# A change to a kernel

A Trainium2 kernel in Tile for eight cores. Each change is traced through the code before it is run; then its result is given, and at the end why.

## The inputs

From the reference program:

~~~python
D_MODEL = 1024
BATCH = 1
SEQ = 1024
DEPTH = 1
CHUNK = 64
N_HEADS_SB = 8
HEAD_DIM_SB = 64
D_SB = N_HEADS_SB * HEAD_DIM_SB
N_GROUPS_SGU = 8
GROUP_DIM_SGU = 64
D_SGU = N_GROUPS_SGU * GROUP_DIM_SGU
SGU_CHUNK = 128
Q_BLOCK = 128
EPS = 1e-6
IN_WIDTHS = (D_SB, D_SB, D_SB, D_SB, D_SGU, D_SGU, D_SGU, D_MODEL, D_MODEL)
D_IN = 4 * D_SB + 3 * D_SGU + 2 * D_MODEL
kernel_name = 'stickbreak_sgu_gated_hybrid'
_drawn_inputs = setup_float32
def setup_float32(seed: int = 0) -> dict:
    key = jax.random.key(0)
    ks = jax.random.split(key, 13)
    f32 = jnp.float32
    x = jax.random.normal(ks[0], (BATCH, SEQ, D_MODEL), f32)
    norm_g = 1.0 + 0.1 * jax.random.normal(ks[1], (DEPTH, D_MODEL), f32)
    w_in = jax.random.normal(ks[2], (DEPTH, D_MODEL, D_IN), f32) * D_MODEL ** -0.5
    sgu_ln_g = 1.0 + 0.1 * jax.random.normal(ks[3], (DEPTH, N_GROUPS_SGU, GROUP_DIM_SGU), f32)
    sgu_ln_b = 0.1 * jax.random.normal(ks[4], (DEPTH, N_GROUPS_SGU, GROUP_DIM_SGU), f32)
    w_spatial = jax.random.normal(ks[5], (DEPTH, N_GROUPS_SGU, SGU_CHUNK, SGU_CHUNK), f32) * SGU_CHUNK ** -0.5
    b_spatial = 1.0 + 0.1 * jax.random.normal(ks[6], (DEPTH, N_GROUPS_SGU, SGU_CHUNK), f32)
    w_up_a = jax.random.normal(ks[7], (DEPTH, D_SB, D_MODEL), f32) * D_SB ** -0.5
    w_up_b = jax.random.normal(ks[8], (DEPTH, D_SGU, D_MODEL), f32) * D_SGU ** -0.5
    w_out = jax.random.normal(ks[9], (DEPTH, D_MODEL, D_MODEL), f32) * D_MODEL ** -0.5
    final_norm_g = 1.0 + 0.1 * jax.random.normal(ks[10], (D_MODEL,), f32)
    return {'x': x, 'norm_g': norm_g, 'w_in': w_in, 'sgu_ln_g': sgu_ln_g, 'sgu_ln_b': sgu_ln_b,
            'w_spatial': w_spatial, 'b_spatial': b_spatial, 'w_up_a': w_up_a, 'w_up_b': w_up_b,
            'w_out': w_out, 'final_norm_g': final_norm_g}
def setup_float32(seed=0):
    import zlib
    import numpy as np
    out = dict(_drawn_inputs(seed))
    spreads = {}
    factors = {'sgu_ln_g': 3.47, 'sgu_ln_b': 3.425, 'b_spatial': 2.735}
    for name, (base, spread) in spreads.items():
        noise = np.random.default_rng([zlib.crc32(name.encode()), seed]).standard_normal(out[name].shape)
        drawn = base * np.exp(spread * noise) if base else spread * noise
        out[name] = __import__('jax').numpy.asarray(drawn.astype(out[name].dtype))
    for name, factor in factors.items():
        out[name] = (out[name] * factor).astype(out[name].dtype)
    return out
def setup_inputs():
    return {k: jnp.asarray(v).astype(jnp.bfloat16) for k, v in setup_float32(0).items()}
~~~

## The kernel

This version passes the check below.

~~~python
from concourse import mybir
import concourse.bass as bass
from concourse.libnrt import PhysicalAddress, get_dma_mask_from_physical
from concourse.replica_groups import logical_to_physical_core_id
BF = mybir.dt.bfloat16
F32 = mybir.dt.float32
ACT = mybir.ActivationFunctionType
ALU = mybir.AluOpType
ENG = mybir.EngineType
EPS = 1e-6
def input_shard_spec():
    return {}
def kernel(tc, ins, outs):
    nc = tc.nc
    x, w_in = ins["x"][0], ins["w_in"][0]
    out = outs[0][0]
    mult, add = ALU.mult, ALU.add
    pid = nc.partition_id()
    def after(inst, dep, why):
        tc.add_manual_dep(inst.ins, dep.ins.name, mybir.DependencyInfo(mybir.DependencyClass.Sync, mybir.DependencyReason.DATA), reason=why)
    with (
        tc.sbuf_pool(name="cst", bufs=1) as cst,
        tc.sbuf_pool(name="big", bufs=1) as big,
        tc.sbuf_pool(name="wk", bufs=2) as wk,
        tc.psum_pool(name="psA", bufs=3) as psA,
        tc.psum_pool(name="psG", bufs=1) as psG,
    ):
        hTo = big.tile([128, 2, 4, 128], BF, name="hTo")
        hTall = big.tile([128, 2, 8, 4, 128], BF, name="hTall")
        hTh = [hTall[:, h] for h in range(2)]
        yb = big.tile([128, 8, 64], BF, name="yb")
        yb_r = big.tile([128, 8, 64], BF, name="yb_r")
        ya = [big.tile([128, 4, 64], BF, name=f"ya{c}") for c in range(2)]
        ya_r = [big.tile([64, 8, 64], BF, name=f"ya_r{c}") for c in range(2)]
        fin = [big.tile([128, 512], BF, name=f"fin{c}") for c in range(2)]
        fin_all = hTall[:].rearrange("p h r k o -> p (h r k o)").rearrange("p (s d) -> p s d", s=8)
        with tc.collective(
            replica_groups=[list(range(8))],
            shared_outs=[hTall[:], yb_r[:], ya_r[0][:], ya_r[1][:]],
            sems=7,
        ) as cc, tc.manual_schedule(engines={ENG.PE, ENG.Activation, ENG.DVE, ENG.Pool, ENG.SP}):
            xa = big.tile([128, 1024], BF, name="xa")
            nc.sync.dma_start(out=xa[:], in_=x[bass.ds(pid * 128, 128), :])
            xo = big.tile([128, 1024], BF, name="xo")
            xr = x.rearrange("(m s a) d -> s m a d", m=8, s=8)
            gbc = cst.tile([128, 1024], BF, name="gbc")
            nc.scalar.dma_start(out=gbc[:], in_=ins["norm_g"][0:1, :].to_broadcast([128, 1024]))
            nc.sync.dma_start(out=xo[:], in_=xr[bass.ds(pid, 1)].rearrange("o m a d -> (o m) a d"))
            epst = cst.tile([128, 1], F32, name="epst")
            nc.gpsimd.memset(epst[:], EPS)
            ident = cst.tile([128, 128], BF, name="ident")
            nc.gpsimd.memset(ident[:], 1.0)
            nc.gpsimd.affine_select(out=ident[:], in_=ident[:], compare_op=ALU.is_equal, fill=0.0, base=0, pattern=[[-1, 128]], channel_multiplier=1)
            wg = big.tile([128, 8, 2048], BF, name="wg")
            wg_src = w_in[:, 3584:5632].rearrange("(k p) c -> p k c", p=128)
            for k in range(0, 8, 4):
                nc.sync.dma_start(out=wg[:, k:k + 4, 0:512], in_=wg_src[:, k:k + 4, 0:512])
            wqk = big.tile([128, 8, 2, 64], BF, name="wqk")
            wn = big.tile([128, 8, 5, 64], BF, name="wn")
            def load_seg(eng, dst, seg):
                eng.dma_start(out=dst, in_=w_in[:, bass.ds(pid * 64 + seg * 512, 64)].rearrange("(k p) c -> p k c", p=128))
            load_seg(nc.sync, wqk[:, :, 0, :], 0)
            load_seg(nc.sync, wqk[:, :, 1, :], 1)
            phalf = cst.tile([128, 8], F32, name="phalf")
            nc.gpsimd.memset(phalf[:], -0.5)
            negtri = cst.tile([128, 128], BF, name="negtri")
            nc.gpsimd.memset(negtri[:], -1.0)
            nc.gpsimd.affine_select(out=negtri[:], in_=negtri[:], compare_op=ALU.is_ge, fill=0.0, base=0, pattern=[[-1, 128]], channel_multiplier=1)
            negones = cst.tile([128, 128], BF, name="negones")
            nc.gpsimd.memset(negones[:], -1.0)
            mneg = cst.tile([128, 128], BF, name="mneg")
            nc.gpsimd.memset(mneg[:], 0.0)
            nc.gpsimd.affine_select(out=mneg[:], in_=mneg[:], compare_op=ALU.is_gt, fill=-30000.0, base=0, pattern=[[1, 128]], channel_multiplier=-1)
            m01 = cst.tile([128, 128], BF, name="m01")
            nc.gpsimd.memset(m01[:], 1.0)
            nc.gpsimd.affine_select(out=m01[:], in_=m01[:], compare_op=ALU.is_gt, fill=0.0, base=0, pattern=[[1, 128]], channel_multiplier=-1)
            pairm = cst.tile([128, 128], F32, name="pairm")
            nc.gpsimd.memset(pairm[:], 0.0)
            for base in (0, 64, -64):
                nc.gpsimd.affine_select(out=pairm[:], in_=pairm[:], compare_op=ALU.not_equal, fill=1.0, base=base, pattern=[[-1, 128]], channel_multiplier=1)
            def norm_t(src, dst):
                junk = wk.tile([128, 1024], BF, name="junk")
                ss = wk.tile([128, 1], F32, name="ss")
                rs = wk.tile([128, 1], F32, name="rs")
                nc.scalar.activation(junk[:], src[:], ACT.Square, accum_out=ss[:])
                nc.scalar.activation(ss[:], ss[:], ACT.Sqrt, scale=1.0 / 1024, bias=epst[:])
                xg = wk.tile([128, 1024], BF, name="xg")
                nc.vector.tensor_mul(xg[:], src[:], gbc[:])
                nc.vector.reciprocal(rs[:], ss[:])
                xs = wk.tile([128, 1024], BF, name="xs")
                for h in range(2):
                    nc.vector.tensor_scalar(xs[:, h * 512:(h + 1) * 512], xg[:, h * 512:(h + 1) * 512], rs[:], None, mult)
                for h in range(2):
                    pt = psA.tile([128, 4, 128], BF, name="pt", tag="A")
                    for k in range(4):
                        nc.tensor.transpose(pt[:, k, :], xs[:, (h * 4 + k) * 128:(h * 4 + k + 1) * 128], ident[:])
                    if h == 0:
                        nc.vector.tensor_copy(dst[:, h], pt[:])
                    else:
                        nc.scalar.activation(dst[:, h], pt[:], ACT.Copy)
            hTa = big.tile([128, 2, 4, 128], BF, name="hTa")
            norm_t(xa, hTa)
            ag = []
            for h in range(2):
                cc.remote_dma_broadcast_einops(hTh[h].rearrange("p r k o -> p r (k o)"), hTa[:, h].rearrange("p k o -> p (k o)"), remote_sem=cc.sems[h], repeat="R p f -> S p R f")
                ag.append(cc.triggers[-1])
            norm_t(xo, hTo)
            cc.wait_inc(cc.sems[0], 16, acquire=[hTh[0]])
            cc.wait_inc(cc.sems[1], 16, acquire=[hTh[1]])
            for s in range(5):
                load_seg(nc.gpsimd, wn[:, :, s, :], s + 2)
            lngb = cst.tile([128, 64], BF, name="lngb")
            lnbb = cst.tile([128, 64], BF, name="lnbb")
            wsp = cst.tile([128, 128], BF, name="wsp")
            bsp = cst.tile([128, 1], BF, name="bsp")
            d = nc.sync.dma_start(out=wsp[:], in_=ins["w_spatial"][0, bass.ds(pid, 1)].rearrange("o t s -> (o t) s"))
            after(d, ag[1], "weights behind the gather")
            nc.sync.dma_start(out=lngb[:], in_=ins["sgu_ln_g"][0, bass.ds(pid, 1), :].to_broadcast([128, 64]))
            nc.sync.dma_start(out=lnbb[:], in_=ins["sgu_ln_b"][0, bass.ds(pid, 1), :].to_broadcast([128, 64]))
            nc.sync.dma_start(out=bsp[:], in_=ins["b_spatial"][0, bass.ds(pid, 1)].rearrange("o t -> t o"))
            for q in range(1, 4):
                for k in range(0, 8, 4):
                    nc.sync.dma_start(out=wg[:, k:k + 4, q * 512:(q + 1) * 512], in_=wg_src[:, k:k + 4, q * 512:(q + 1) * 512])
            wub = big.tile([128, 4, 1024], BF, name="wub")
            wua = big.tile([128, 4, 1024], BF, name="wua")
            wo = big.tile([128, 8, 1024], BF, name="wo")
            nc.sync.dma_start(out=wub[:], in_=ins["w_up_b"][0].rearrange("(k p) d -> p k d", p=128))
            nc.sync.dma_start(out=wua[:], in_=ins["w_up_a"][0].rearrange("(k p) d -> p k d", p=128))
            nc.sync.dma_start(out=wo[:], in_=ins["w_out"][0].rearrange("(k p) d -> p k d", p=128))
            xo2 = big.tile([128, 2, 512], BF, name="xo2")
            fg = cst.tile([128, 512], BF, name="fg")
            xc = x.rearrange("(c n s a) (h e) -> c h s n a e", c=2, n=4, s=8, h=2)
            for h in range(2):
                for c in range(2):
                    nc.sync.dma_start(out=xo2[h * 64:(h + 1) * 64, c, :], in_=xc[c, h, bass.ds(pid, 1)].rearrange("o n a e -> (o n) a e"))
                nc.sync.dma_start(out=fg[h * 64:(h + 1) * 64, :], in_=ins["final_norm_g"].rearrange("(h d) -> h d", h=2)[h:h + 1, :].to_broadcast([64, 512]))
            tg = big.tile([128, 16, 128], BF, name="tg")
            graw = big.tile([128, 4, 128], F32, name="graw")
            def gates_mm(q):
                pg = psA.tile([128, 4, 128], F32, name="pg", tag="A")
                for i in range(4):
                    m = q * 4 + i
                    for k in range(8):
                        nc.tensor.matmul(pg[:, i, :], wg[:, k, m * 128:(m + 1) * 128], hTo[:, k // 4, k % 4, :], start=(k == 0), stop=(k == 7))
                return pg
            pg = gates_mm(0)
            nc.vector.tensor_copy(graw[:], pg[:])
            qT = big.tile([64, 1024], BF, name="qT")
            kT = big.tile([64, 1024], BF, name="kT")
            pq = [psA.tile([128, 512], F32, name=f"pq{c}", tag="A") for c in range(2)]
            for h in range(2):
                for c in (1, 0):
                    for k in range(4):
                        rhs = hTh[h][:, c * 4:(c + 1) * 4, k, :]
                        nc.tensor.matmul(pq[c][:], wqk[:, h * 4 + k].rearrange("p a c -> p (a c)"), rhs, start=(h == 0 and k == 0), stop=(h == 1 and k == 3))
            for c in (1, 0):
                cs = slice(c * 512, (c + 1) * 512)
                nc.scalar.activation(qT[:, cs], pq[c][0:64, :], ACT.Copy, scale=0.125)
                nc.vector.tensor_copy(kT[:, cs], pq[c][64:128, :])
            raw = big.tile([128, 8, 5, 64], BF, name="raw")
            def nat_block(b):
                pn = psA.tile([128, 320], F32, name="pn", tag="A")
                for k in range(8):
                    nc.tensor.matmul(pn[:], hTh[k // 4][:, b, k % 4, :], wn[:, k].rearrange("p a c -> p (a c)"), start=(k == 0), stop=(k == 7))
                nc.vector.tensor_copy(raw[:, b].rearrange("p a c -> p (a c)"), pn[:])
            groups = [
                [(1, 4, 0), (1, 5, 512), (1, 7, 896)],
                [(0, 0, 0), (0, 1, 512), (0, 3, 896)],
                [(1, 6, 0), (0, 2, 256)],
                [(1, 0, 0), (1, 1, 512)],
                [(1, 2, 0), (1, 3, 512)],
            ]
            gw = [1024, 1024, 512, 1024, 1024]
            gtag = ["g0", "g1", "g2", "g0", "g1"]
            where = {(c, j): (g, off) for g, gr in enumerate(groups) for c, j, off in gr}
            SP = [big.tile([128, gw[g]], BF, name=f"SP{g}") for g in range(5)]
            W = [big.tile([128, gw[g]], BF, name=f"W{g}") for g in range(5)]
            PS = {}
            def tstart(c, j):
                return max(j * 128, c * 512)
            def cols(t, c, j, b0, b1):
                g, off = where[(c, j)]
                o = off - tstart(c, j)
                return t[g][:, o + b0 * 128:o + b1 * 128]
            def phase1(g):
                ps = psG.tile([128, gw[g]], F32, name=f"ps{g}", tag=gtag[g])
                PS[g] = ps
                for c, j, off in groups[g]:
                    t0, t1 = tstart(c, j), (c + 1) * 512
                    nc.tensor.matmul(ps[:, off:off + t1 - t0], kT[:, j * 128:(j + 1) * 128], qT[:, t0:t1], start=(off % 512 == 0), stop=False, skip_group_check=True)
                nc.scalar.activation(SP[g][:], ps[:], ACT.Softplus)
            def masks(g):
                for c, j, off in groups[g]:
                    if j * 128 >= c * 512:
                        sl = SP[g][:, off:off + 128]
                        nc.vector.tensor_mul(sl, sl, m01[:])
            R = {}
            def rsum(c, j):
                top, lo = c * 4 + 3, max(j + 2, c * 4)
                n = (top + 1 - lo) * 128
                r = big.tile([128, n], BF, name=f"R{c}_{j}")
                s1 = cols(SP, c, j + 1, lo, top + 1)
                if lo == j + 2:
                    nc.vector.tensor_add(r[:, :128], s1[:, :128], cols(SP, c, j + 2, lo, lo + 1))
                    if n > 128:
                        r1, _ = R[(c, j + 1)]
                        nc.vector.tensor_add(r[:, 128:n], s1[:, 128:n], r1[:, :n - 128])
                else:
                    r1, lo1 = R[(c, j + 1)]
                    assert lo1 == lo
                    nc.vector.tensor_add(r[:], s1, r1[:])
                R[(c, j)] = (r, lo)
            def phase2(g):
                ps = PS[g]
                for c, j, off in groups[g]:
                    top = c * 4 + 3
                    t0, t1 = tstart(c, j), (c + 1) * 512
                    n = t1 - t0
                    mm = []
                    if j * 128 >= c * 512:
                        mm.append((off, 128, ident[:], mneg[:]))
                    if j < top:
                        lo = max(j + 1, c * 4)
                        if j + 1 >= c * 4:
                            mm.append((off + (j + 1) * 128 - t0, 128, negones[:], cols(SP, c, j + 1, j + 1, j + 2)))
                            lo = j + 2
                        if lo <= top:
                            r, rlo = R[(c, j)]
                            mm.append((off + lo * 128 - t0, (top + 1 - lo) * 128, negones[:], r[:, (lo - rlo) * 128:(top + 1 - rlo) * 128]))
                    mm.append((off, n, negtri[:], SP[g][:, off:off + n]))
                    for i, (o, m, l, r) in enumerate(mm):
                        nc.tensor.matmul(ps[:, o:o + m], l, r, start=False, stop=(i == len(mm) - 1), skip_group_check=True)
                nc.scalar.activation(W[g][:], ps[:], ACT.Exp)
            sz = big.tile([128, 8, 2, 64], BF, name="sz")
            def av(c):
                po = psA.tile([128, 4, 64], F32, name="po", tag="A")
                for b in range(4):
                    bb = c * 4 + b
                    for j in range(bb + 1):
                        nc.tensor.matmul(po[:, b, :], cols(W, c, j, bb, bb + 1), raw[:, j, 0, :], start=(j == 0), stop=(j == bb))
                nc.vector.tensor_tensor(ya[c][:], po[:], sz[:, c * 4:c * 4 + 4, 0, :], mult)
                cc.remote_dma_broadcast_einops(ya_r[c][:], ya[c][:], remote_sem=cc.sems[2 + c], rearrange="R (S a) n c -> S (n a) R c", sizes={"a": 16})
                cc.wait_inc(cc.sems[2 + c], 16, acquire=[ya_r[c][:]])
            phase1(0)
            phase1(1)
            phase1(2)
            nat_block(0)
            nat_block(1)
            masks(0)
            masks(1)
            masks(2)
            for c in (1, 0):
                rsum(c, c * 4 + 1)
                rsum(c, c * 4)
            nat_block(2)
            nat_block(3)
            phase2(0)
            phase2(1)
            phase2(2)
            nat_block(4)
            nat_block(5)
            rsum(1, 3)
            phase1(3)
            phase1(4)
            nat_block(6)
            nat_block(7)
            rsum(1, 2)
            rsum(1, 1)
            rsum(1, 0)
            gel = big.tile([128, 8, 2, 64], F32, name="gel")
            nc.scalar.activation(gel[:], raw[:, :, 2:4, :], ACT.Gelu_apprx_tanh)
            th = big.tile([128, 8, 2, 64], BF, name="th")
            nc.scalar.activation(th[:], raw[:, :, 1:5:3, :], ACT.Tanh, scale=0.5)
            pg = gates_mm(1)
            phase2(3)
            phase2(4)
            nc.scalar.activation(tg[:, 0:4, :], graw[:], ACT.Tanh, scale=0.5)
            nc.scalar.activation(tg[:, 4:8, :], pg[:], ACT.Tanh, scale=0.5)
            nc.vector.scalar_tensor_tensor(sz[:, :, 0, :], th[:, :, 0, :], 1.0, raw[:, :, 1, :], add, mult)
            av(0)
            st = big.tile([128, 8, 6], F32, name="st")
            for n in range(8):
                nc.vector.bn_stats(st[:, n, :], gel[:, n, 1, :])
            sm = {k: big.tile([128, 8], F32, name=f"sm_{k}") for k in ("mu", "df", "d2", "v", "v2", "v3", "rs", "nm")}
            nc.vector.tensor_add(sm["mu"][:], st[:, :, 1], st[:, :, 4])
            nc.vector.tensor_sub(sm["df"][:], st[:, :, 1], st[:, :, 4])
            nc.vector.tensor_add(sm["v"][:], st[:, :, 2], st[:, :, 5])
            nc.vector.tensor_mul(sm["d2"][:], sm["df"][:], sm["df"][:])
            nc.vector.tensor_scalar(sm["nm"][:], sm["mu"][:], 0.5, None, mult)
            nc.vector.scalar_tensor_tensor(sm["v2"][:], sm["d2"][:], 16.0, sm["v"][:], mult, add)
            nc.vector.tensor_scalar(sm["v3"][:], sm["v2"][:], 1.0 / 64, EPS, mult, add)
            nc.gpsimd.tensor_tensor(sm["rs"][:], sm["v3"][:], phalf[:], ALU.pow)
            nc.vector.scalar_tensor_tensor(sz[:, :, 1, :], th[:, :, 1, :], 1.0, raw[:, :, 4, :], add, mult)
            vn = big.tile([128, 8, 64], F32, name="vn")
            vnb = big.tile([128, 8, 64], BF, name="vnb")
            sh = [128, 8, 64]
            nc.vector.tensor_tensor(vn[:], gel[:, :, 1, :], sm["nm"][:].unsqueeze(2).to_broadcast(sh), ALU.subtract)
            nc.vector.memset(wsp[0:64, 64:128], 0.0)
            bspf = cst.tile([128, 1], F32, name="bspf")
            nc.vector.tensor_copy(bspf[:], bsp[:])
            nc.vector.tensor_tensor(vn[:], vn[:], sm["rs"][:].unsqueeze(2).to_broadcast(sh), mult)
            nc.vector.tensor_tensor(vn[:], vn[:], lngb[:].unsqueeze(1).to_broadcast(sh), mult)
            nc.vector.tensor_tensor(vnb[:], vn[:], lnbb[:].unsqueeze(1).to_broadcast(sh), add)
            wspT = cst.tile([128, 128], BF, name="wspT")
            pw = psA.tile([128, 128], BF, name="pw", tag="A")
            nc.tensor.transpose(pw[:], wsp[:], ident[:])
            nc.vector.tensor_copy(wspT[:], pw[:])
            pg = gates_mm(2)
            nc.scalar.activation(tg[:, 8:12, :], pg[:], ACT.Tanh, scale=0.5)
            av(1)
            pm = psA.tile([128, 8, 64], F32, name="pm", tag="A")
            nc.tensor.matmul(pm[:], wspT[:], vnb[:], start=True, stop=True)
            ybt = big.tile([128, 8, 64], BF, name="ybt")
            nc.vector.scalar_tensor_tensor(ybt[:], pm[:], bspf[:], gel[:, :, 0, :], add, mult)
            nc.vector.tensor_mul(yb[:], ybt[:], sz[:, :, 1, :])
            cc.remote_dma_broadcast_einops(yb_r[:], yb[:], remote_sem=cc.sems[4], rearrange="R (S a) n c -> S (n a) R c", sizes={"a": 16})
            cc.wait_inc(cc.sems[4], 16, acquire=[yb_r[:]])
            pg = gates_mm(3)
            nc.scalar.activation(tg[:, 12:16, :], pg[:], ACT.Tanh, scale=0.5)
            def up_a(c):
                pT2 = psA.tile([128, 4, 64], BF, name="pT2", tag="A")
                for k in range(4):
                    nc.tensor.transpose(pT2[:, k, :], ya_r[c][:].rearrange("p r c -> p (r c)")[:, k * 128:(k + 1) * 128], ident[0:64, 0:64])
                yaT = wk.tile([128, 4, 64], BF, name="yaT")
                nc.vector.tensor_copy(yaT[:], pT2[:])
                pa = psA.tile([128, 8, 64], F32, name="pa", tag="A")
                for m in range(8):
                    for k in range(4):
                        nc.tensor.matmul(pa[:, m, :], wua[:, k, m * 128:(m + 1) * 128], yaT[:, k, :], start=(k == 0), stop=(k == 3))
                mA = wk.tile([128, 8, 64], F32, name="mA")
                nc.vector.scalar_tensor_tensor(mA[:], tg[:, 0:8, c * 64:(c + 1) * 64], 1.0, pa[:], add, mult)
                return mA
            mA0 = up_a(0)
            pT = psA.tile([128, 4, 128], BF, name="pT", tag="A")
            for k in range(4):
                nc.tensor.transpose(pT[:, k, :], yb_r[:].rearrange("p r c -> p (r c)")[:, k * 128:(k + 1) * 128], ident[:])
            ybT = big.tile([128, 4, 128], BF, name="ybT")
            nc.vector.tensor_copy(ybT[:], pT[:])
            mB = big.tile([128, 8, 128], F32, name="mB")
            pb = psG.tile([128, 8, 128], F32, name="pb", tag="g0")
            for m in range(8):
                for k in range(4):
                    nc.tensor.matmul(pb[:, m, :], wub[:, k, m * 128:(m + 1) * 128], ybT[:, k, :], start=(k == 0), stop=(k == 3))
            for hh in range(2):
                hs = slice(hh * 4, hh * 4 + 4)
                nc.vector.scalar_tensor_tensor(mB[:, hs, :], tg[:, 8 + hh * 4:12 + hh * 4, :], 1.0, pb[:, hs, :], add, mult)
            def finish(i, c, mA):
                mT = wk.tile([128, 8, 64], BF, name="mT")
                po2 = psA.tile([128, 512], F32, name="po2", tag="A")
                for hh in range(2):
                    hs = slice(hh * 4, hh * 4 + 4)
                    nc.vector.tensor_add(mT[:, hs, :], mA[:, hs, :], mB[:, hs, c * 64:(c + 1) * 64])
                for k in range(8):
                    for h in range(2):
                        nc.tensor.matmul(po2[h * 64:(h + 1) * 64, :], mT[:, k, :], wo[:, k, h * 512:(h + 1) * 512], start=(k == 0), stop=(k == 7))
                y = wk.tile([128, 512], F32, name="y")
                s2 = wk.tile([128, 1], F32, name="s2")
                r2 = wk.tile([128, 1], F32, name="r2")
                junk2 = wk.tile([128, 512], BF, name="junk2")
                nc.vector.scalar_tensor_tensor(y[:], po2[:], 0.25, xo2[:, c, :], mult, add)
                nc.scalar.activation(junk2[:], y[:], ACT.Square, accum_out=s2[:])
                pss = psA.tile([128, 1], F32, name="pss", tag="A")
                nc.tensor.matmul(pss[:], pairm[:], s2[:], start=True, stop=True)
                nc.scalar.activation(s2[:], pss[:], ACT.Sqrt, scale=1.0 / 1024, bias=epst[:])
                nc.vector.reciprocal(r2[:], s2[:])
                nc.vector.scalar_tensor_tensor(fin[c][:], y[:], r2[:], fg[:], mult, mult)
            finish(0, 0, mA0)
            mA1 = up_a(1)
            finish(1, 1, mA1)
            for arm in tc.SwitchCoreId([ENG.Pool], n=128):
                rank = arm.logical % 8
                first = arm.logical - rank
                phys = [logical_to_physical_core_id(first + r, arm.node_id_4) for r in range(8)]
                masks_in = [get_dma_mask_from_physical(p, phys[0]) for p in phys]
                to = PhysicalAddress.from_phys(phys[0], node_id=arm.node_id_4)
                for c in range(2):
                    for h in range(2):
                        cc.remote_dma(fin_all[c * 64:(c + 1) * 64, rank, h * 512:(h + 1) * 512], fin[c][h * 64:(h + 1) * 64, :], remote_sem=cc.sems[5 + c], pid=to.pnc, routing_id=to.rid, dma_engine_mask=masks_in[rank])
                if rank == 0:
                    for c in range(2):
                        cc.wait_inc(cc.sems[5 + c], 2 * sum(m.bit_count() for m in masks_in), acquire=[fin_all[c * 64:(c + 1) * 64]])
            orow = out.rearrange("(c n s a) d -> c n a s d", c=2, n=4, s=8)
            for c in range(2):
                for n in range(4):
                    o = c * 64 + n * 16
                    (nc.sync, nc.scalar)[n % 2].dma_start(out=orow[c, n], in_=fin_all[o:o + 16])
~~~

## The check

Each version is built for the chip and then run in the instruction-level simulator with its race detector on. The run must end, and the outputs must be finite and agree with the reference within bounds. A version can fail by a data race, a semaphore race, a deadlock, NaN or inf, wrong values, a read of memory that it has not written, or a refusal by the build. The simulator fills memory that was never written with NaN and refuses most reads of bytes that still belong to an earlier tile. Tile gives a tile its slot at its first write; tiles of one tag take their slots in the order in which the code first writes them, while other ready work may be reordered; a deadlock over slots is found when the kernel is built.

## Change 1, to the kernel above

~~~diff
--- before.py
+++ after.py
@@ -16,8 +16,6 @@
     out = outs[0][0]
     mult, add = ALU.mult, ALU.add
     pid = nc.partition_id()
-    def after(inst, dep, why):
-        tc.add_manual_dep(inst.ins, dep.ins.name, mybir.DependencyInfo(mybir.DependencyClass.Sync, mybir.DependencyReason.DATA), reason=why)
     with (
         tc.sbuf_pool(name="cst", bufs=1) as cst,
         tc.sbuf_pool(name="big", bufs=1) as big,
@@ -25,44 +23,46 @@
         tc.psum_pool(name="psA", bufs=3) as psA,
         tc.psum_pool(name="psG", bufs=1) as psG,
     ):
-        hTo = big.tile([128, 2, 4, 128], BF, name="hTo")
-        hTall = big.tile([128, 2, 8, 4, 128], BF, name="hTall")
-        hTh = [hTall[:, h] for h in range(2)]
+        hTo = big.tile([128, 8, 8, 16], BF, name="hTo")
+        hT = big.tile([128, 8, 1024], BF, name="hT")
         yb = big.tile([128, 8, 64], BF, name="yb")
         yb_r = big.tile([128, 8, 64], BF, name="yb_r")
         ya = [big.tile([128, 4, 64], BF, name=f"ya{c}") for c in range(2)]
         ya_r = [big.tile([64, 8, 64], BF, name=f"ya_r{c}") for c in range(2)]
         fin = [big.tile([128, 512], BF, name=f"fin{c}") for c in range(2)]
-        fin_all = hTall[:].rearrange("p h r k o -> p (h r k o)").rearrange("p (s d) -> p s d", s=8)
+        fin_all = hT
         with tc.collective(
             replica_groups=[list(range(8))],
-            shared_outs=[hTall[:], yb_r[:], ya_r[0][:], ya_r[1][:]],
-            sems=7,
+            shared_outs=[hT[:], yb_r[:], ya_r[0][:], ya_r[1][:]],
+            sems=5,
         ) as cc, tc.manual_schedule(engines={ENG.PE, ENG.Activation, ENG.DVE, ENG.Pool, ENG.SP}):
-            xa = big.tile([128, 1024], BF, name="xa")
-            nc.sync.dma_start(out=xa[:], in_=x[bass.ds(pid * 128, 128), :])
-            xo = big.tile([128, 1024], BF, name="xo")
-            xr = x.rearrange("(m s a) d -> s m a d", m=8, s=8)
-            gbc = cst.tile([128, 1024], BF, name="gbc")
-            nc.scalar.dma_start(out=gbc[:], in_=ins["norm_g"][0:1, :].to_broadcast([128, 1024]))
-            nc.sync.dma_start(out=xo[:], in_=xr[bass.ds(pid, 1)].rearrange("o m a d -> (o m) a d"))
-            epst = cst.tile([128, 1], F32, name="epst")
-            nc.gpsimd.memset(epst[:], EPS)
+            xt = big.tile([128, 8, 1024], BF, name="xt")
+            wqk = big.tile([128, 8, 2, 64], BF, name="wqk")
+            wn = big.tile([128, 8, 5, 64], BF, name="wn")
+            def load_seg(eng, dst, seg):
+                return eng.dma_start(out=dst, in_=w_in[:, bass.ds(pid * 64 + seg * 512, 64)].rearrange("(k p) c -> p k c", p=128))
+            for b in range(4):
+                nc.sync.dma_start(out=xt[:, b, :], in_=x[b * 128:(b + 1) * 128, :])
+            ngr = cst.tile([8, 128], BF, name="ngr")
+            nc.scalar.dma_start(out=ngr[:], in_=ins["norm_g"][0].rearrange("(k p) -> k p", p=128))
+            load_seg(nc.sync, wqk[:, :, 0, :], 0)
+            load_seg(nc.sync, wqk[:, :, 1, :], 1)
+            for b in range(4, 8):
+                nc.sync.dma_start(out=xt[:, b, :], in_=x[b * 128:(b + 1) * 128, :])
+            for s in range(5):
+                load_seg(nc.sync, wn[:, :, s, :], s + 2)
+            wg = big.tile([128, 8, 2048], BF, name="wg")
+            wg_src = w_in[:, 3584:5632].rearrange("(k p) c -> p k c", p=128)
             ident = cst.tile([128, 128], BF, name="ident")
             nc.gpsimd.memset(ident[:], 1.0)
             nc.gpsimd.affine_select(out=ident[:], in_=ident[:], compare_op=ALU.is_equal, fill=0.0, base=0, pattern=[[-1, 128]], channel_multiplier=1)
-            wg = big.tile([128, 8, 2048], BF, name="wg")
-            wg_src = w_in[:, 3584:5632].rearrange("(k p) c -> p k c", p=128)
-            for k in range(0, 8, 4):
-                nc.sync.dma_start(out=wg[:, k:k + 4, 0:512], in_=wg_src[:, k:k + 4, 0:512])
-            wqk = big.tile([128, 8, 2, 64], BF, name="wqk")
-            wn = big.tile([128, 8, 5, 64], BF, name="wn")
-            def load_seg(eng, dst, seg):
-                eng.dma_start(out=dst, in_=w_in[:, bass.ds(pid * 64 + seg * 512, 64)].rearrange("(k p) c -> p k c", p=128))
-            load_seg(nc.sync, wqk[:, :, 0, :], 0)
-            load_seg(nc.sync, wqk[:, :, 1, :], 1)
+            epst = cst.tile([128, 1], F32, name="epst")
+            nc.gpsimd.memset(epst[:], EPS)
             phalf = cst.tile([128, 8], F32, name="phalf")
             nc.gpsimd.memset(phalf[:], -0.5)
+            m01 = cst.tile([128, 128], BF, name="m01")
+            nc.gpsimd.memset(m01[:], 1.0)
+            nc.gpsimd.affine_select(out=m01[:], in_=m01[:], compare_op=ALU.is_gt, fill=0.0, base=0, pattern=[[1, 128]], channel_multiplier=-1)
             negtri = cst.tile([128, 128], BF, name="negtri")
             nc.gpsimd.memset(negtri[:], -1.0)
             nc.gpsimd.affine_select(out=negtri[:], in_=negtri[:], compare_op=ALU.is_ge, fill=0.0, base=0, pattern=[[-1, 128]], channel_multiplier=1)
@@ -71,54 +71,65 @@
             mneg = cst.tile([128, 128], BF, name="mneg")
             nc.gpsimd.memset(mneg[:], 0.0)
             nc.gpsimd.affine_select(out=mneg[:], in_=mneg[:], compare_op=ALU.is_gt, fill=-30000.0, base=0, pattern=[[1, 128]], channel_multiplier=-1)
-            m01 = cst.tile([128, 128], BF, name="m01")
-            nc.gpsimd.memset(m01[:], 1.0)
-            nc.gpsimd.affine_select(out=m01[:], in_=m01[:], compare_op=ALU.is_gt, fill=0.0, base=0, pattern=[[1, 128]], channel_multiplier=-1)
             pairm = cst.tile([128, 128], F32, name="pairm")
             nc.gpsimd.memset(pairm[:], 0.0)
             for base in (0, 64, -64):
                 nc.gpsimd.affine_select(out=pairm[:], in_=pairm[:], compare_op=ALU.not_equal, fill=1.0, base=base, pattern=[[-1, 128]], channel_multiplier=1)
-            def norm_t(src, dst):
+            gT = cst.tile([128, 8], BF, name="gT")
+            pg0 = psA.tile([128, 8], BF, name="pg0", tag="A")
+            nc.tensor.transpose(pg0[:], ngr[:], ident[0:8, 0:8])
+            nc.vector.tensor_copy(gT[:], pg0[:])
+            ss = cst.tile([128, 8], F32, name="ss")
+            rs = cst.tile([128, 8], F32, name="rs")
+            rhi = cst.tile([128, 8], BF, name="rhi")
+            rlo = cst.tile([128, 8], BF, name="rlo")
+            rsB = big.tile([128, 1024], F32, name="rsB")
+            qT = big.tile([64, 1024], BF, name="qT")
+            kT = big.tile([64, 1024], BF, name="kT")
+            def x_block(b):
                 junk = wk.tile([128, 1024], BF, name="junk")
-                ss = wk.tile([128, 1], F32, name="ss")
-                rs = wk.tile([128, 1], F32, name="rs")
-                nc.scalar.activation(junk[:], src[:], ACT.Square, accum_out=ss[:])
-                nc.scalar.activation(ss[:], ss[:], ACT.Sqrt, scale=1.0 / 1024, bias=epst[:])
-                xg = wk.tile([128, 1024], BF, name="xg")
-                nc.vector.tensor_mul(xg[:], src[:], gbc[:])
-                nc.vector.reciprocal(rs[:], ss[:])
-                xs = wk.tile([128, 1024], BF, name="xs")
-                for h in range(2):
-                    nc.vector.tensor_scalar(xs[:, h * 512:(h + 1) * 512], xg[:, h * 512:(h + 1) * 512], rs[:], None, mult)
-                for h in range(2):
-                    pt = psA.tile([128, 4, 128], BF, name="pt", tag="A")
-                    for k in range(4):
-                        nc.tensor.transpose(pt[:, k, :], xs[:, (h * 4 + k) * 128:(h * 4 + k + 1) * 128], ident[:])
-                    if h == 0:
-                        nc.vector.tensor_copy(dst[:, h], pt[:])
-                    else:
-                        nc.scalar.activation(dst[:, h], pt[:], ACT.Copy)
-            hTa = big.tile([128, 2, 4, 128], BF, name="hTa")
-            norm_t(xa, hTa)
-            ag = []
-            for h in range(2):
-                cc.remote_dma_broadcast_einops(hTh[h].rearrange("p r k o -> p r (k o)"), hTa[:, h].rearrange("p k o -> p (k o)"), remote_sem=cc.sems[h], repeat="R p f -> S p R f")
-                ag.append(cc.triggers[-1])
-            norm_t(xo, hTo)
-            cc.wait_inc(cc.sems[0], 16, acquire=[hTh[0]])
-            cc.wait_inc(cc.sems[1], 16, acquire=[hTh[1]])
-            for s in range(5):
-                load_seg(nc.gpsimd, wn[:, :, s, :], s + 2)
+                nc.scalar.activation(junk[:], xt[:, b, :], ACT.Square, accum_out=ss[:, b:b + 1])
+                pt = psA.tile([128, 8, 128], BF, name="pt", tag="A")
+                for k in range(8):
+                    nc.tensor.transpose(pt[:, k, :], xt[:, b, k * 128:(k + 1) * 128], ident[:])
+                nc.vector.tensor_tensor(hT[:, :, b * 128:(b + 1) * 128], pt[:], gT[:].unsqueeze(2).to_broadcast([128, 8, 128]), mult)
+            def row_scale(c):
+                b4 = slice(c * 4, c * 4 + 4)
+                nc.scalar.activation(rs[:, b4], ss[:, b4], ACT.Sqrt, scale=1.0 / 1024, bias=epst[:])
+                nc.vector.reciprocal(rs[:, b4], rs[:, b4])
+                nc.vector.tensor_copy(rhi[:, b4], rs[:, b4])
+                nc.vector.tensor_sub(rlo[:, b4], rs[:, b4], rhi[:, b4])
+            def row_bcast(c):
+                pr = psG.tile([128, 512], F32, name="pr", tag="g2")
+                for b in range(4):
+                    bb = c * 4 + b
+                    for i, r in enumerate((rhi, rlo)):
+                        nc.tensor.matmul(pr[:, b * 128:(b + 1) * 128], r[:, bb:bb + 1].to_broadcast([128, 128]), ident[:], start=(i == 0), stop=(i == 1))
+                nc.scalar.activation(rsB[:, c * 512:(c + 1) * 512], pr[:], ACT.Copy)
+            def qk(c):
+                cs = slice(c * 512, (c + 1) * 512)
+                pq = psA.tile([128, 512], F32, name="pq", tag="A")
+                for k in range(8):
+                    nc.tensor.matmul(pq[:], wqk[:, k].rearrange("p a c -> p (a c)"), hT[:, k, cs], start=(k == 0), stop=(k == 7))
+                nc.vector.tensor_tensor(kT[:, cs], pq[64:128, :], rsB[64:128, cs], mult)
+                nc.vector.scalar_tensor_tensor(qT[:, cs], pq[0:64, :], 0.125, rsB[0:64, cs], mult, mult)
+            for b in range(4):
+                x_block(b)
+            row_scale(0)
+            row_bcast(0)
+            qk(0)
+            for b in range(4, 8):
+                x_block(b)
+            row_scale(1)
             lngb = cst.tile([128, 64], BF, name="lngb")
             lnbb = cst.tile([128, 64], BF, name="lnbb")
             wsp = cst.tile([128, 128], BF, name="wsp")
             bsp = cst.tile([128, 1], BF, name="bsp")
-            d = nc.sync.dma_start(out=wsp[:], in_=ins["w_spatial"][0, bass.ds(pid, 1)].rearrange("o t s -> (o t) s"))
-            after(d, ag[1], "weights behind the gather")
+            nc.sync.dma_start(out=wsp[:], in_=ins["w_spatial"][0, bass.ds(pid, 1)].rearrange("o t s -> (o t) s"))
             nc.sync.dma_start(out=lngb[:], in_=ins["sgu_ln_g"][0, bass.ds(pid, 1), :].to_broadcast([128, 64]))
             nc.sync.dma_start(out=lnbb[:], in_=ins["sgu_ln_b"][0, bass.ds(pid, 1), :].to_broadcast([128, 64]))
             nc.sync.dma_start(out=bsp[:], in_=ins["b_spatial"][0, bass.ds(pid, 1)].rearrange("o t -> t o"))
-            for q in range(1, 4):
+            for q in range(4):
                 for k in range(0, 8, 4):
                     nc.sync.dma_start(out=wg[:, k:k + 4, q * 512:(q + 1) * 512], in_=wg_src[:, k:k + 4, q * 512:(q + 1) * 512])
             wub = big.tile([128, 4, 1024], BF, name="wub")
@@ -135,34 +146,19 @@
                     nc.sync.dma_start(out=xo2[h * 64:(h + 1) * 64, c, :], in_=xc[c, h, bass.ds(pid, 1)].rearrange("o n a e -> (o n) a e"))
                 nc.sync.dma_start(out=fg[h * 64:(h + 1) * 64, :], in_=ins["final_norm_g"].rearrange("(h d) -> h d", h=2)[h:h + 1, :].to_broadcast([64, 512]))
             tg = big.tile([128, 16, 128], BF, name="tg")
-            graw = big.tile([128, 4, 128], F32, name="graw")
             def gates_mm(q):
                 pg = psA.tile([128, 4, 128], F32, name="pg", tag="A")
                 for i in range(4):
                     m = q * 4 + i
                     for k in range(8):
-                        nc.tensor.matmul(pg[:, i, :], wg[:, k, m * 128:(m + 1) * 128], hTo[:, k // 4, k % 4, :], start=(k == 0), stop=(k == 7))
+                        nc.tensor.matmul(pg[:, i, :], wg[:, k, m * 128:(m + 1) * 128], hTo[:, k].rearrange("p m a -> p (m a)"), start=(k == 0), stop=(k == 7))
                 return pg
-            pg = gates_mm(0)
-            nc.vector.tensor_copy(graw[:], pg[:])
-            qT = big.tile([64, 1024], BF, name="qT")
-            kT = big.tile([64, 1024], BF, name="kT")
-            pq = [psA.tile([128, 512], F32, name=f"pq{c}", tag="A") for c in range(2)]
-            for h in range(2):
-                for c in (1, 0):
-                    for k in range(4):
-                        rhs = hTh[h][:, c * 4:(c + 1) * 4, k, :]
-                        nc.tensor.matmul(pq[c][:], wqk[:, h * 4 + k].rearrange("p a c -> p (a c)"), rhs, start=(h == 0 and k == 0), stop=(h == 1 and k == 3))
-            for c in (1, 0):
-                cs = slice(c * 512, (c + 1) * 512)
-                nc.scalar.activation(qT[:, cs], pq[c][0:64, :], ACT.Copy, scale=0.125)
-                nc.vector.tensor_copy(kT[:, cs], pq[c][64:128, :])
             raw = big.tile([128, 8, 5, 64], BF, name="raw")
             def nat_block(b):
                 pn = psA.tile([128, 320], F32, name="pn", tag="A")
                 for k in range(8):
-                    nc.tensor.matmul(pn[:], hTh[k // 4][:, b, k % 4, :], wn[:, k].rearrange("p a c -> p (a c)"), start=(k == 0), stop=(k == 7))
-                nc.vector.tensor_copy(raw[:, b].rearrange("p a c -> p (a c)"), pn[:])
+                    nc.tensor.matmul(pn[:], hT[:, k, b * 128:(b + 1) * 128], wn[:, k].rearrange("p a c -> p (a c)"), start=(k == 0), stop=(k == 7))
+                nc.vector.tensor_scalar(raw[:, b].rearrange("p a c -> p (a c)"), pn[:], rs[:, b:b + 1], None, mult)
             groups = [
                 [(1, 4, 0), (1, 5, 512), (1, 7, 896)],
                 [(0, 0, 0), (0, 1, 512), (0, 3, 896)],
@@ -239,29 +235,34 @@
                     for j in range(bb + 1):
                         nc.tensor.matmul(po[:, b, :], cols(W, c, j, bb, bb + 1), raw[:, j, 0, :], start=(j == 0), stop=(j == bb))
                 nc.vector.tensor_tensor(ya[c][:], po[:], sz[:, c * 4:c * 4 + 4, 0, :], mult)
-                cc.remote_dma_broadcast_einops(ya_r[c][:], ya[c][:], remote_sem=cc.sems[2 + c], rearrange="R (S a) n c -> S (n a) R c", sizes={"a": 16})
-                cc.wait_inc(cc.sems[2 + c], 16, acquire=[ya_r[c][:]])
+                cc.remote_dma_broadcast_einops(ya_r[c][:], ya[c][:], remote_sem=cc.sems[c], rearrange="R (S a) n c -> S (n a) R c", sizes={"a": 16})
+                cc.wait_inc(cc.sems[c], 16, acquire=[ya_r[c][:]])
+            phase1(1)
+            row_bcast(1)
+            qk(1)
+            own = bass.ds(pid * 16, 16)
+            nc.gpsimd.tensor_tensor(hTo[:], hT[:].rearrange("p k (m a) -> p k m a", a=128)[:, :, :, own], rsB[:].rearrange("p (m a) -> p m a", a=128)[:, :, own].unsqueeze(1).to_broadcast([128, 8, 8, 16]), mult)
+            masks(1)
+            rsum(0, 1)
+            nat_block(0)
+            phase1(2)
             phase1(0)
-            phase1(1)
-            phase1(2)
-            nat_block(0)
             nat_block(1)
+            masks(2)
+            rsum(0, 0)
             masks(0)
-            masks(1)
-            masks(2)
-            for c in (1, 0):
-                rsum(c, c * 4 + 1)
-                rsum(c, c * 4)
+            rsum(1, 5)
+            rsum(1, 4)
             nat_block(2)
             nat_block(3)
-            phase2(0)
             phase2(1)
             phase2(2)
+            phase2(0)
             nat_block(4)
-            nat_block(5)
             rsum(1, 3)
             phase1(3)
             phase1(4)
+            nat_block(5)
             nat_block(6)
             nat_block(7)
             rsum(1, 2)
@@ -271,11 +272,12 @@
             nc.scalar.activation(gel[:], raw[:, :, 2:4, :], ACT.Gelu_apprx_tanh)
             th = big.tile([128, 8, 2, 64], BF, name="th")
             nc.scalar.activation(th[:], raw[:, :, 1:5:3, :], ACT.Tanh, scale=0.5)
-            pg = gates_mm(1)
+            pg = [gates_mm(0)]
             phase2(3)
             phase2(4)
-            nc.scalar.activation(tg[:, 0:4, :], graw[:], ACT.Tanh, scale=0.5)
-            nc.scalar.activation(tg[:, 4:8, :], pg[:], ACT.Tanh, scale=0.5)
+            pg.append(gates_mm(1))
+            for q in range(2):
+                nc.scalar.activation(tg[:, q * 4:q * 4 + 4, :], pg[q][:], ACT.Tanh, scale=0.5)
             nc.vector.scalar_tensor_tensor(sz[:, :, 0, :], th[:, :, 0, :], 1.0, raw[:, :, 1, :], add, mult)
             av(0)
             st = big.tile([128, 8, 6], F32, name="st")
@@ -313,8 +315,8 @@
             ybt = big.tile([128, 8, 64], BF, name="ybt")
             nc.vector.scalar_tensor_tensor(ybt[:], pm[:], bspf[:], gel[:, :, 0, :], add, mult)
             nc.vector.tensor_mul(yb[:], ybt[:], sz[:, :, 1, :])
-            cc.remote_dma_broadcast_einops(yb_r[:], yb[:], remote_sem=cc.sems[4], rearrange="R (S a) n c -> S (n a) R c", sizes={"a": 16})
-            cc.wait_inc(cc.sems[4], 16, acquire=[yb_r[:]])
+            cc.remote_dma_broadcast_einops(yb_r[:], yb[:], remote_sem=cc.sems[2], rearrange="R (S a) n c -> S (n a) R c", sizes={"a": 16})
+            cc.wait_inc(cc.sems[2], 16, acquire=[yb_r[:]])
             pg = gates_mm(3)
             nc.scalar.activation(tg[:, 12:16, :], pg[:], ACT.Tanh, scale=0.5)
             def up_a(c):
@@ -375,12 +377,12 @@
                 to = PhysicalAddress.from_phys(phys[0], node_id=arm.node_id_4)
                 for c in range(2):
                     for h in range(2):
-                        cc.remote_dma(fin_all[c * 64:(c + 1) * 64, rank, h * 512:(h + 1) * 512], fin[c][h * 64:(h + 1) * 64, :], remote_sem=cc.sems[5 + c], pid=to.pnc, routing_id=to.rid, dma_engine_mask=masks_in[rank])
+                        cc.remote_dma(fin_all[c * 64:(c + 1) * 64, rank, h * 512:(h + 1) * 512], fin[c][h * 64:(h + 1) * 64, :], remote_sem=cc.sems[3 + c], pid=to.pnc, routing_id=to.rid, dma_engine_mask=masks_in[rank])
                 if rank == 0:
                     for c in range(2):
-                        cc.wait_inc(cc.sems[5 + c], 2 * sum(m.bit_count() for m in masks_in), acquire=[fin_all[c * 64:(c + 1) * 64]])
+                        cc.wait_inc(cc.sems[3 + c], 2 * sum(m.bit_count() for m in masks_in), acquire=[fin_all[c * 64:(c + 1) * 64]])
             orow = out.rearrange("(c n s a) d -> c n a s d", c=2, n=4, s=8)
             for c in range(2):
                 for n in range(4):
                     o = c * 64 + n * 16
-                    (nc.sync, nc.scalar)[n % 2].dma_start(out=orow[c, n], in_=fin_all[o:o + 16])
+                    (nc.sync, nc.scalar)[c * (n % 2)].dma_start(out=orow[c, n], in_=fin_all[o:o + 16])
~~~

### Trace

1. The diff, hunk by hunk.
 - `after` goes. `hTo` becomes [128, 8, 8, 16]; `hTall` becomes `hT` [128, 8, 1024]; `fin_all = hT`; `sems` goes 7 to 5.
 - `xa`, `xo`, `gbc`, `xg`, `xs`, `hTa` and the h gather with its two waits go. `xt` [128, 8, 1024], `ngr`, `gT`, `rhi`, `rlo` and `rsB` come; `ss` and `rs` move to `cst`.
 - New helpers are `x_block`, `row_scale`, `row_bcast` (psG tag g2) and `qk` (psA tag A).
 - `wg` is loaded whole later. `gates_mm` and `nat_block` read the new layouts, and `nat_block` scales by `rs`.
 - `graw` goes. The ya semaphores become 0 and 1, yb 2, fin 3 and 4.
 - The order of `phase1`, `masks`, `rsum` and `phase2` changes, with an `hTo` product on GpSimd among them.
 - Two gate tiles are held at once; the output queues become `c * (n % 2)`.

2. Names. The two uses of `after` and `ag` disappear with their definitions. Every later `hTh` becomes `hT`. Semaphore indices run 0 to 4 against `sems=5`, one use each, and the counts beside them are unchanged. Closed.

3. `gT`. `nc.tensor.transpose(pg0[:], ngr[:], ident[0:8, 0:8])` turns [8, 128] into [128, 8], bf16 in and out. `ngr[k, p]` is gain k*128+p, so `gT[p, k]` suits `hT[p, k, t]`. `ident` is written on Pool before use. Correct.

4. `x_block(b)`, b=0, 3, 7. `pt` is 8*128*2 = 2048 bytes, one bank. Eight transposes fill disjoint 256-byte runs, each even in length, as the Trainium skill requires of 2-byte transposes to land at their own addresses. The DVE product has one PSUM input and the SBUF `gT`. It writes columns b*128 to b*128+127. `ss[:, b:b + 1]` is distinct per block.

5. `row_scale` and `row_bcast`. Is the step-0 stationary operand right? It gives lhsT[p, m] = r[p], and against the identity out[m, n] = r[n]. The high part starts, the low part adds, in each 128-column slice, one group closed before the next starts. A later `start` clears bits over the bank but not data, and a finished slice is not added to again. The sum hi+lo restores nearly fp32. `rsB` therefore holds the row factor on all partitions.

6. PSUM. psA has 3 banks; g0 and g1 take 1024*4 = 4096 bytes, two banks each; g2 takes one with `pr` of 2048 bytes. The sum is 8. Tag g2 is first written by `pr(0)`, `pr(1)`, then `ps2`, and each `pr` is read by ScalarE before `phase1(2)`. g0 goes ps0, ps3, pb; g1 goes ps1, ps4. The `phase2` calls on 0 and 1 precede `phase1(3)` and `phase1(4)`. No slot cycle appears.

7. `qk(c)`. `kT` takes `pq[64:128]` and `rsB[64:128]`, one PSUM and one SBUF input; `qT` likewise from 0 to 63 with 0.125. `qk(0)` writes columns 0 to 511, and these are all that `phase1(1)` reads, since its pairs are (0,0), (0,1) and (0,3). Closed.

8. `hTo` on Pool reads `hT` and `rsB`, both SBUF. Index m*128 + pid*16 + a matches the old `xo` order "(m s a)". It follows both `row_bcast` calls, so `rsB` is complete. Legal by the memory rules.

9. Does a peer's final write into rank 0's `hT` meet rank 0's reads? A peer's `fin` needs `ya_r`, and that needs rank 0's `ya`. On rank 0, `gates_mm(0)` waits for `hTo` and precedes `av(0)` on the PE, and `av(1)` reads all of `raw`, made by the nat blocks. The reads are ordered ahead.

10. The reordered middle needs each read traced. New order: `phase1(1)`, `row_bcast(1)`, `qk(1)`, `hTo`, `masks(1)`, `rsum(0, 1)`, `nat_block(0)`, `phase1(2)`, `phase1(0)`. `phase1(g)` is the first writer of `SP[g]`, by `nc.scalar.activation(SP[g][:], ps[:], ACT.Softplus)`.
 At this point `phase1(1)` alone has run, so `SP[1]` alone is written.
 Run `rsum(0, 1)`: top = 3, lo = max(3, 0) = 3, n = 128. `s1 = cols(SP, c, j + 1, lo, top + 1)` is `cols(SP, 0, 2, 3, 4)`.
 The group list is context, unaltered: (0, 2, 256) stands in `[(1, 6, 0), (0, 2, 256)]`, which is group 2. `tstart(0, 2)` = 256, o = 0, so the slice is `SP[2][:, 384:512]`.
 lo equals j+2, so `nc.vector.tensor_add(r[:, :128], s1[:, :128], cols(SP, c, j + 2, lo, lo + 1))` reads it, with the other operand `SP[1][:, 896:1024]` from (0, 3).

11. Could anything have written `SP[2]` before? The tile is created by `big.tile` with its own name; the only writers are the Softplus of `phase1(2)` and the in-place product of `masks(2)`, both later in the code. Dependencies follow program order: the later Softplus becomes a write after this read, not its producer. Nothing can move the write ahead. So the add reads bytes that this program has not written, before the tile has its first write. The old order ran all three `phase1` and all three `masks` before any `rsum`.

12. Other trips. `rsum(0, 0)` reads (0, 1), (0, 2) and R(0, 1), after `masks(2)`. `rsum(1, 5)` reads (1, 6) and (1, 7), after `phase1(0)` and `masks(0)`. `rsum(1, 4)`, `rsum(1, 3)` and the rest follow. Only `rsum(0, 1)` comes too early.

13. Gates: two `pg` tiles plus `po` make three psA slots, and the ScalarE Tanh releases precede later needs. Closed.

14. Weighing: steps 2 to 9 and 13 close. Step 10 holds on every schedule: `SP[2]` is read before its first write. If the build lets it through, the fault itself is the unwritten read, and the forecast is that it is reported as such. A refusal by the build is the smaller alternative.

Verdict before the run: it reads memory that it has not written, or goes out of bounds (chance of passing: 3 in 100).

### Result

The version read memory that it had not written, or went out of bounds.

~~~text
concourse.bass_interp.WorkerFailure: Worker process crashed during simulation: 1 (exit code 1), 2 (exit code 1), 3 (exit code 1), 4 (exit code 1), 5 (exit code 1), 6 (exit code 1), 7 (exit code 1), 8 (exit code 1)
Worker 1 raised RuntimeError: Attempt to read data for sbuf tensor SP2_353 (id: 58) accessed memory that's uninitialized
(The other workers' errors are in this exception's `raised`, and on stderr.)
~~~

## Trying a fix

Step 10 found it: the unwritten sbuf tensor `SP2_353` is `SP[2]`, whose columns 384 to 511 `rsum(0, 1)` adds before `phase1(2)`. The repair must put that sum after the Softplus; beside `rsum(0, 0)`, its first consumer, it also follows `masks(2)`. No other `rsum` comes too early.

~~~diff
--- before.py
+++ after.py
@@ -244,5 +244,4 @@
             nc.gpsimd.tensor_tensor(hTo[:], hT[:].rearrange("p k (m a) -> p k m a", a=128)[:, :, :, own], rsB[:].rearrange("p (m a) -> p m a", a=128)[:, :, own].unsqueeze(1).to_broadcast([128, 8, 8, 16]), mult)
             masks(1)
-            rsum(0, 1)
             nat_block(0)
             phase1(2)
@@ -250,4 +249,5 @@
             nat_block(1)
             masks(2)
+            rsum(0, 1)
             rsum(0, 0)
             masks(0)
~~~

`phase1(2)` and `masks(2)` now write `SP[2]` before `rsum(0, 1)` reads it, and `R[(0, 1)]` still exists before `rsum(0, 0)` and `phase2(1)` use it. No tile, slot or semaphore count changes. The remaining risk is a second fault that the stopped run hid, such as a race of the final writes into `hT` with its early reads, or lost precision; the chain through `ya` and `yb` makes the race unlikely. Chance of passing: 89 in 100.

The patched version passed the check.

The run confirms the order: the sum now follows the Softplus that fills its slice, and the check passes, though the patched version was not run on a chip. The patch cures the fault. It orders the sum a little later than needed, since directly behind `phase1(2)` would do, and gives up the early place ahead of the `nat_block(0)` copy on DVE. The code shows no other place to mend.

## Why change 1 failed

The rule that decides the case is that a read needs an earlier write in program order. It comes from the code and the message: Tile derives dependencies from the order of the code, so a read that stands ahead of the first write gets no producer. Before the change the `phase1` and `masks` calls on groups 0, 1 and 2 stood ahead of the first `rsum`.

A chip would be harmed too, by the code: the add would take whatever bytes SBUF held, and R(0, 1) feeds `phase2(1)` and, through `rsum(0, 0)`, the rest of that chain. Not run on a chip.

The trace in hindsight. The forecast was right. Step 10 decided it, and step 11 showed that no write could come before.

Step 9 is false in one reason: `av(1)` reads only `raw[:, j, 0, :]`, segment 0 of each block, and not all of `raw`. Its conclusion stands, since `ya[0]` takes `sz[:, c * 4:c * 4 + 4, 0, :]`, and the instruction that writes `sz[:, :, 0, :]` reads segment 1 of all eight blocks and so follows every `nat_block`.

The patched version, which differs by moving one line, settles for this check the doubts closed in steps 2 to 9 and 13, the `hTo` product on Pool and the final write into `hT` among them.

To carry over. When calls to helpers that fill and read tables of tiles are reordered, expand each moved call's indices to the tile it reads, neighbours such as j+1 and j+2 included, and check that this tile's first writer stands earlier in the code.
